# A change to a kernel

A Trainium2 kernel in Tile. Each change is traced through the code before it is run; then its result is given, and at the end why.

## The inputs

From the reference program:

~~~python
D_MODEL = 1024
BATCH = 1
SEQ = 512
DEPTH = 2
D_MIX = D_MODEL
CONV_W = D_MIX // 4
CONV_K = 31
POOL_W = D_MIX // 4
POOL_WINDOWS = (2, 4, 8, 16)
POOL_G = 4
POOL_GW = POOL_W // POOL_G
HEAD_DIM = 64
ATTN_W = D_MIX // 2
N_HEADS = ATTN_W // HEAD_DIM
IDX_HEADS = 4
IDX_DIM = 64
TOPK_MAX = 256
Q_BLOCK = 128
ROPE_THETA = 10000.0
PLE_DIM = 256
EPS = 1e-6
SPLITS = (CONV_W, CONV_W, CONV_W,
          POOL_W, POOL_W,
          ATTN_W, ATTN_W, ATTN_W, ATTN_W,
          IDX_HEADS * IDX_DIM, IDX_DIM, IDX_HEADS)
D_IN = 3 * CONV_W + 2 * POOL_W + 4 * ATTN_W + IDX_HEADS * IDX_DIM + IDX_DIM + IDX_HEADS
N_META = 16
H_A = 4
QK_NOPE = 128
QK_ROPE = 64
V_DIM = 128
Q_LORA = 256
KV_LORA = 128
H_B = 8
N_B = 64
RW = H_B * N_B
DECAY_LORA = 64
AAA_LORA = 64
GATE_LORA = 128
VRES_LORA = 32
RWKV_GN_EPS = 64e-5
MIX = H_A * V_DIM + RW
MLA_COLS = Q_LORA + KV_LORA + QK_ROPE
RWKV_COLS = 3 * RW + 2 * DECAY_LORA + 2 * AAA_LORA + GATE_LORA
IN_COLS = MLA_COLS + RWKV_COLS
def setup_inputs(seed=0):
    out = dict(first_inputs(seed))
    for name, value in second_inputs(seed + 1).items():
        if name != "x":
            out[name + "_2"] = value
    return out
def setup_inputs(seed=0):
    import zlib
    import numpy as np
    out = dict(_drawn_inputs(seed))
    spreads = {}
    factors = {'conv_dw_b': 4.052,
     'conv_ln_b': 8.0,
     'conv_pw_b': 4.11,
     'pool_b': 4.48,
     'mla_q_norm_2': 8.0,
     'mla_kv_norm_2': 4.697,
     'mla_out_norm_2': 6.317,
     'rwkv_w2_2': 4.129,
     'rwkv_k_k_2': 8.0,
     'rwkv_k_a_2': 4.715,
     'rwkv_gn_g_2': 8.0,
     'rwkv_gn_b_2': 8.0,
     'rwkv_v0_2': 3.174,
     'rwkv_v1_2': 2.749,
     'rwkv_v2_2': 2.78,
     'moe_b_group_2': 8.0,
     'moe_b_expert_2': 8.0}
    for name, (base, spread) in spreads.items():
        noise = np.random.default_rng([zlib.crc32(name.encode()), seed]).standard_normal(out[name].shape)
        drawn = base * np.exp(spread * noise) if base else spread * noise
        out[name] = __import__('jax').numpy.asarray(drawn.astype(out[name].dtype))
    for name, factor in factors.items():
        out[name] = (out[name] * factor).astype(out[name].dtype)
    return out
~~~

## The kernel

This version passes the check below. Parts that the changes do not touch are left out, as marked.

~~~python
import math
from contextlib import ExitStack
import numpy as np
import concourse.bass as bass
import concourse.tile as tile
from concourse import mybir
F32 = mybir.dt.float32
F32R = mybir.dt.float32r
I32 = mybir.dt.int32
AF = mybir.ActivationFunctionType
ALU = mybir.AluOpType
AX = mybir.AxisListType
PSUM = bass.MemoryType.PSUM
DRAM = bass.MemoryType.DRAM
D = 1024
S = 512
NM = 16
L2 = 528
HALF = 264
# ... lines 20 to 47 left out
TT = [(0, 16), (16, 128), (144, 128), (272, 128), (400, 128)]
# ... lines 49 to 51 left out
    for t, (t0, n) in enumerate(TT):
# ... lines 53 to 57 left out
def shape_constants2():
# ... lines 59 to 63 left out
    c["ident"] = np.eye(128, dtype=np.float32)
# ... lines 65 to 78 left out
        same = (i[:, None] // (2 * m)) == (i[None, :] // (2 * m))
# ... lines 80 to 84 left out
    for j in range(8):
        c[f"row{j}"] = ((r[:, None] // 8 == r[None, :] // 8) & (r[:, None] % 8 == j)).astype(np.float32)
# ... lines 87 to 116 left out
    P1[_k] = _o
    _o += _n
N_P1 = _o
def cols(v):
    return np.ascontiguousarray(v.reshape(-1, 128).T)
# ... lines 122 to 128 stand in the diff
def pack_p2(x, l):
    p = np.zeros((128, N_P2), np.float32)
    def put(k, v):
        c = cols(np.asarray(v).reshape(-1))
        p[:, P2[k]:P2[k] + c.shape[1]] = c
    for k, n in (("mup", "rwkv_mu_prev"), ("mun", "rwkv_mu_next"), ("w0", "rwkv_w0"), ("a0", "rwkv_a0"), ("k_k", "rwkv_k_k"),
# ... lines 135 to 140 stand in the diff
def pack_p1(x, l):
    b = x["b_in"][l]
    p = np.zeros((128, N_P1), np.float32)
    p[:, P1["b_in"]:P1["b_in"] + 28] = cols(b[:3584])
    p[:68, P1["b_ki"]] = b[3584:3652]
# ... lines 146 to 151 left out
class K:
    def __init__(self, tc, A, es):
        self.tc, self.nc, self.A = tc, tc.nc, A
        self.dr = es.enter_context(tc.tile_pool(name="dr", bufs=1, space=DRAM))
        self.g2 = None
        self.sb = None
        self.n = 0
    def pool(self, es, name, nps=6, nps2=1):
        self.sb = es.enter_context(self.tc.tile_pool(name=name, bufs=1))
        self.pp = es.enter_context(self.tc.tile_pool(name="p" + name, bufs=8, space=PSUM))
        self.nps, self.nps2 = nps, nps2
    def t(self, tag, shape, bufs, dt=F32):
        self.n += 1
        return self.sb.tile(list(shape), dt, tag=tag, name=f"{tag}_{self.n}", bufs=bufs)
    def ps(self):
        self.n += 1
        return self.pp.tile([128, 512], F32, tag="ps", name=f"ps_{self.n}", bufs=self.nps)
    def ps2(self):
        self.n += 1
        return self.pp.tile([128, 2, 512], F32, tag="ps2", name=f"ps2_{self.n}", bufs=self.nps2)
    def w8(self):
        return self.g_tile("w8", [128, 2304], self.NW)
# ... lines 174 to 177 left out
    def sm(self):
        return self.t("sm", [128, 8], 24)
    def c(self, name):
        o, n = self.where[name]
        return self.const[:, o:o + n]
    def constants(self, name, where, n):
        mk = self.t if self.g2 is None else self.g_tile
# ... lines 185 to 195 left out
    def rsq(self, out, src):
        self.nc.gpsimd.tensor_tensor(out, src, self.mhalf[:out.shape[0], :out.shape[1]], op=ALU.pow)
# ... lines 198 to 202 left out
    def evac(self, out, ps, eng="v"):
        if eng == "v":
            self.nc.vector.tensor_copy(out, ps)
        else:
            self.nc.scalar.activation(out, ps, AF.Copy)
# ... lines 208 to 241 left out
    def rms_rstd(self, tiles, eps):
        nc = self.nc
        n = len(tiles)
        ss, rs = self.sm(), self.sm()
# ... lines 246 to 252 left out
        ps = self.ps()
# ... lines 254 to 258 left out
        ps = self.ps()
# ... lines 260 to 273 left out
    def first_layer(self, l, h):
        nc, A = self.nc, self.A
# ... lines 276 to 283 left out
        rs = self.rms_rstd(h, 1e-6)
        grow = self.t("row4", [128, 1024], 1)
        nc.sync.dma_start(grow, A["norm_g"][l:l + 1].to_broadcast([128, 1024]))
        def normed(t):
            nt = self.b4()
            nc.vector.scalar_tensor_tensor(nt, h[t], rs[:, t:t + 1], grow, op0=ALU.mult, op1=ALU.mult)
            return nt
# ... lines 291 to 294 left out
        ps = self.zT(wk, 0, nT, 68)
# ... lines 296 to 387 left out
        def dense():
# ... lines 389 to 406 left out
            for j in range(2):
# ... lines 408 to 422 left out
                for half in range(2):
                    r = slice(half * 64, half * 64 + 64)
                    sm = sums[(2, 4, 8, 16)[2 * j + half]]
# ... lines 426 to 445 left out
            mean = self.a()[:, :S]
            nc.scalar.activation(mean, ps, AF.Copy, scale=1.0 / 256)
            sq = []
# ... lines 449 to 481 left out
        for t in range(4):
            nk = (t + 1) * 128
            for hp in range(4):
                mx, nb, sm, rc = self.sm(), self.sm(), self.sm(), self.sm()
# ... lines 486 to 495 left out
                for i in range(2):
                    nc.scalar.activation(pt[i][:, :nk], pt[i][:, :nk], AF.Exp, bias=nb[:, i:i + 1], scale=0.125,
                                         accum_out=sm[:, i:i + 1])
# ... lines 499 to 502 left out
                    nc.gpsimd.tensor_scalar(dg, self.c("ident"), rc[:, i:i + 1], 1.0, op0=ALU.mult, op1=ALU.mult)
# ... lines 504 to 521 left out
        for _ in fill or ():
# ... lines 523 to 538 left out
        hT = self.transposed(lambda t: h[t])
# ... lines 540 to 542 left out
        for c in range(4):
            wt = self.split_cols(A["ple_gate_w"][l], c * 256, 256)
            for t in range(4):
# ... lines 546 to 549 left out
                for kk in range(8):
                    self.mm3(pg[:, :256], [x[:, kk, t * 128:(t + 1) * 128] for x in hT], [x[:, kk] for x in wt], kk == 0, kk == 7)
                s = self.t("plt", [128, 256], 3)
                nc.scalar.activation(s, pg[:, :256], AF.Tanh, scale=0.5)
# ... lines 554 to 556 left out
    def psa(self, tag, bufs):
        self.n += 1
        return self.pp.tile([128, 512], F32, tag=tag, name=f"{tag}_{self.n}", bufs=bufs)
    def lnexp(self, ps, scale, eps, n):
# ... lines 561 to 563 left out
        nc.scalar.activation(r[:p], ps[:, :n], AF.Ln, scale=scale, bias=self.eps_tiles[eps][:p])
        nc.scalar.activation(r[:p], r[:p], AF.Exp, scale=-0.5)
# ... lines 566 to 578 left out
    NU, NBIG = (12, 12), 21
    nu = 11
    AHEAD = 300
    def u(self):
        return self.t("u", [128, 576], self.nu)
    def big(self):
        return self.t("big", [128, 1152], self.NBIG)
    def gy(self):
        return self.g_tile("gy", [128, 2, L2], 4)
    def g_tile(self, tag, shape, bufs, dt=F32):
        self.n += 1
        return self.g2.tile(list(shape), dt, tag=tag, name=f"{tag}_{self.n}", bufs=bufs)
    def h_tile(self):
        return self.t("h", [128, 1024], 5)
    def row_tile(self):
        return self.t("row", [128, 1024], 2)
    def row(self, src, n=1024):
# ... lines 596 to 633 stand in the diff
        pi = self.t("posi", [128, 512], 1, I32)
        nc.sync.dma_start(pi, self.A["positions"].to_broadcast([128, 512]))
        a, k, m = self.u()[:, :L2], self.u()[:, :L2], self.u()[:, :L2]
        nc.vector.tensor_copy(a[:, NM:], pi)
        nc.vector.tensor_scalar(a[:, NM:], a[:, NM:], float(NM), None, op0=ALU.add)
        nc.vector.tensor_copy(a[:, :NM], self.c("iota32")[:, :NM])
# ... lines 640 to 643 left out
        nc.vector.tensor_scalar(k, k, magic, None, op0=ALU.subtract)
# ... lines 645 to 649 left out
        lim = 3.1415925
        nc.vector.tensor_scalar(k, a, math.pi / 2, None, op0=ALU.add)
        nc.vector.tensor_scalar(m, k, lim, -2 * math.pi, op0=ALU.is_gt, op1=ALU.mult)
        nc.vector.tensor_tensor(k, k, m, op=ALU.add)
        for j, x in enumerate((k, a)):
# ... lines 655 to 674 stand in the diff
            for x in range(2):
                self.nc.tensor.matmul(ps[x][:m, :HALF], a, b[:, x * HALF:(x + 1) * HALF],
                                      start=start and k == 0, stop=stop and k == len(lhs) - 1)
        return ps
    def lnexp2(self, ps, scale, eps, out=None):
        nc = self.nc
        r = self.u()[:, :L2] if out is None else out
        for x in range(2):
            nc.scalar.activation(r[:, x * HALF:(x + 1) * HALF], ps[x][:, :HALF], AF.Ln, scale=scale,
                                 bias=self.eps_tiles[eps])
        nc.scalar.activation(r, r, AF.Exp, scale=-0.5)
        return r
    def pc(self, name, i=0, half=False):
        p = self.ph2 if half else self.pv2
        return p[:, P2[name] + i:P2[name] + i + 1]
    def proj_weights(self, l, tiles):
        wt = self.w8()[:, :2048].rearrange("p (j k c) -> p j k c", j=2, k=8)
        for j, i in enumerate(tiles):
# ... lines 693 to 695 left out
    def proj_tile(self, w, hT):
        return self.halves([w[:, k] for k in range(8)], hT, ps=[self.sc(), self.sc()])
    def sc(self):
        return self.psa("sc", 3)
    def both(self, out, ps):
        self.nc.scalar.activation(out[:, :HALF], ps[0][:, :HALF], AF.Copy)
        self.nc.vector.tensor_copy(out[:, HALF:], ps[1][:, :HALF])
    def shifted(self, i, w, hT):
        nc = self.nc
        ps = self.proj_tile(w, hT)
# ... lines 706 to 708 left out
        nc.vector.scalar_tensor_tensor(u[:, 1:], p[:, :-1], self.pc("mup", i), u[:, 1:], op0=ALU.mult, op1=ALU.add)
        nc.vector.scalar_tensor_tensor(u[:, :-1], p[:, 1:], self.pc("mun", i), u[:, :-1], op0=ALU.mult, op1=ALU.add)
# ... lines 711 to 713 left out
    def fill(self, l, hT, hs, yd, od, tiles):
        nc = self.nc
        att = self.dr.tile([2, 2, 128, L2], F32, tag="att", name=f"att_{l}", bufs=1)
        for i in range(1, 4):
            for xs in ((i, 4 + i), (8 + i,)):
                if xs[0] in self.done:
                    continue
                ws = self.proj_weights(l, [4 + x for x in xs])
                for x, w in zip(xs, ws):
                    self.shifted(x, w, hT)
                    self.done.add(x)
                    yield 7.2
            if i == 1:
                for j in range(2):
                    ws = self.proj_weights(l, [2 * j, 2 * j + 1])
                    for x, w in enumerate(ws):
                        z = self.u()[:, :L2]
                        ps = self.proj_tile(w, hT)
# ... lines 732 to 735 left out
        yield from self.mla(l, yd, 0 not in tiles)
        yield from self.out_parts(l, hs, yd, od, tiles)
    def rope2(self, z, o, cos, sin):
        nc = self.nc
        ps = self.halves([self.c("swap")], [z])
        w = self.u()[:, :L2]
        for x in range(2):
            xs = slice(x * HALF, (x + 1) * HALF)
# ... lines 744 to 746 left out
    def rms_rows(self, tiles, gains, width):
        nc = self.nc
        sq = [self.u()[:, :L2] for _ in tiles]
# ... lines 750 to 755 left out
        nc, A = self.nc, self.A
# ... lines 757 to 794 left out
        for t, (t0, n) in enumerate(TT):
# ... lines 796 to 806 left out
    def mla(self, l, yd, last):
# ... lines 808 to 813 left out
        def scores(h, t):
            t0, n = TT[t]
            ps, o = self.sc(), self.mslot * 160
            self.mslot = (self.mslot + 1) % 3
            qn, kn = qks[h][:, 0], qks[h][:, 1]
# ... lines 819 to 823 left out
            sm, p = self.sm(), self.u()
# ... lines 825 to 834 left out
            nc.gpsimd.tensor_scalar(dg[:n, :n], self.c("ident")[:n, :n], sm[:n, 3:4], 1.0, op0=ALU.mult, op1=ALU.mult)
            return ps, o + 2 * NM, p, dg
        def values(h, t, ps, o, p, dg):
            t0, n = TT[t]
# ... lines 839 to 857 left out
        for i, (h, t) in enumerate(units):
            if t == units[0][1]:
                hc = slice(h * 128, (h + 1) * 128)
                v0, v = self.t("v0", [NM, 128], 2), self.u()[:, :512].rearrange("p (t c) -> p t c", t=4)
# ... lines 862 to 877 left out
            nc.vector.scalar_tensor_tensor(out, out, self.pc("on", h), s, op0=ALU.mult, op1=ALU.mult)
# ... lines 879 to 896 left out
        nc, A = self.nc, self.A
# ... lines 898 to 902 left out
        ps = [self.ps(), self.ps()]
# ... lines 904 to 909 left out
    def mixers(self, l, hT, hs, yd, od, tiles):
        nc = self.nc
        self.rw = self.dr.tile([12, 128, L2], F32, tag="rw", name=f"rw_{l}", bufs=1)
        self.mu0 = self.t("mu0", [128, 15], 1)
        mup, mun = [self.pv2[:, P2[k]:P2[k] + 15] for k in ("mup", "mun")]
        nc.vector.tensor_tensor(self.mu0, mup, mun, op=ALU.add)
        nc.vector.tensor_scalar(self.mu0, self.mu0, -1.0, 1.0, op0=ALU.mult, op1=ALU.add)
        if l == 0:
            self.vfirst = self.dr.tile([4, 128, L2], F32, tag="vfirst", name="vfirst", bufs=1)
        first = (12, 0, 4, 8, 13, 14) if l == 0 else (12, 0, 4, 13, 8, 9, 10, 11, 14)
        low = [None] * 3
        self.side = self.dr.tile([5, 128, L2], F32, tag="side", name=f"side_{l}", bufs=1)
        self.done = set()
        for j in range(0, len(first), 2):
            for i, w in zip(first[j:j + 2], self.proj_weights(l, [4 + x for x in first[j:j + 2]])):
                u = self.shifted(i, w, hT)
# ... lines 926 to 930 left out
                if i == 14:
                    nc.scalar.activation(u, u, AF.Tanh, scale=0.5)
# ... lines 933 to 937 left out
        pairs = [self.rwkv_pair(l, i, low, self.v2, self.vlow, yd) for i in range(4)]
        fill = self.fill(l, hT, hs, yd, od, tiles)
# ... lines 940 to 942 left out
        while fill is not None or any(x != "end" for x in state):
            n += self.RATE
            while fill is not None and (n > 0 or all(x == "end" for x in state)):
                c = next(fill, "end")
                if c is None:
# ... lines 948 to 952 left out
            for i, g in enumerate(pairs):
# ... lines 954 to 961 left out
            self.ended = next((i for i, x in enumerate(state) if x != "end"), 4)
    ORDER = ("wait", "go", "invert", "double", "chain", "end")
    RULES = {"wait": lambda a, b: a in ("invert", "double", "chain", "end") and b in ("chain", "end"),
             "go": lambda a, b: True,
             "invert": lambda a, b: a in ("double", "chain", "end") and b in ("chain", "end"),
# ... lines 967 to 973 stand in the diff
        idc = self.c("ident")
        wl = self.t("wl", [128, 2, 2, 128], 1)
        nc.gpsimd.memset(wl, 0.0)
        for j, k in enumerate(("rwkv_w2", "rwkv_a2")):
# ... lines 978 to 989 left out
        else:
# ... lines 991 to 993 left out
            for x in range(2):
                nc.scalar.activation(t[:, x * HALF:(x + 1) * HALF], ps[x][:, :HALF], AF.Tanh, scale=0.5,
                                     bias=self.pc("v0", i, True))
            nc.vector.tensor_tensor(vf, vf, V, op=ALU.subtract)
# ... lines 998 to 1000 left out
        nc.vector.tensor_scalar(kk, Kk, self.pc("k_k", i), None, op0=ALU.mult)
        nc.scalar.activation(s, kk, AF.Square)
        rs = self.lnexp2(self.halves([self.c("ones64")], [s]), 1.0, 1e-12)
        nc.vector.tensor_tensor(kk, kk, rs, op=ALU.mult)
# ... lines 1005 to 1008 left out
        nc.vector.tensor_scalar(fk, self.pc("k_a", i, True), -1.0, 1.0, op0=ALU.mult, op1=ALU.add)
        Pe = self.t("pe", [128, 9, 2], 2)
        def chunk(x, o):
            if o is None:
                return x[:, :16]
            return x[:, 16:].rearrange("p (c n) -> p c n", n=64)[:, o::2]
        for d in range(2):
# ... lines 1016 to 1019 left out
            for j, (dst, nm) in enumerate(((lw[:, 48:], "w0"), (a, "a0"))):
                ps = self.halves([wl[:, j, d]], [low[j]])
                for x in range(2):
                    nc.scalar.activation(dst[:, x * HALF:(x + 1) * HALF], ps[x][:, :HALF], AF.Tanh, scale=0.5,
                                         bias=self.pc(nm, d * 4 + i, True))
# ... lines 1025 to 1031 left out
            nc.gpsimd.tensor_tensor(lw, c, lw, op=ALU.subtract)
            nc.scalar.activation(P, c, AF.Exp)
            nc.scalar.activation(c, c, AF.Exp, scale=-1.0)
            nc.scalar.activation(lw, lw, AF.Exp)
            nc.vector.tensor_scalar(kd, a, self.pc("k_a", i, True), fk, op0=ALU.mult, op1=ALU.add)
# ... lines 1037 to 1060 left out
        ps = self.halves([self.c("ones64")], [bonus])
        for x in range(2):
            xs = slice(x * HALF, (x + 1) * HALF)
# ... lines 1064 to 1067 left out
        ps, p8 = self.ps(), self.ps()
# ... lines 1069 to 1084 left out
        D, E = [self.t(x, [128, 2, 9, 8], 2) for x in ("d8", "e8")]
# ... lines 1086 to 1088 left out
        for d in range(2):
# ... lines 1090 to 1093 left out
            for hh in range(2):
                hs = slice(hh * 64, hh * 64 + 64)
# ... lines 1096 to 1116 left out
            for hh in range(2):
                hs = slice(hh * 64, hh * 64 + 64)
# ... lines 1119 to 1172 left out
        def products(g, left, right):
            ps = self.ps()
            for b in self.blocks(g):
                q, _, o = self.place(*b)
                nc.tensor.matmul(ps[q * 64:q * 64 + 64, o:o + 64], left(*b), right(*b), start=True, stop=True)
            return ps
        def rows(s, hh):
            q = hh if s == 8 else (s + 1) % 2
            return slice(q * 64, q * 64 + 64)
# ... lines 1182 to 1185 left out
        for lev in range(3, 6):
# ... lines 1187 to 1200 left out
            last = lev == 5
# ... lines 1202 to 1218 left out
        pc, py = self.ps(), self.ps()
# ... lines 1220 to 1222 left out
        for s in range(9):
# ... lines 1224 to 1226 left out
            with self.tc.high_priority(offset=self.AHEAD):
                if s:
# ... lines 1229 to 1238 left out
                    else:
                        for d, hh in four:
                            hs = slice(hh * 64, hh * 64 + 64)
# ... lines 1242 to 1250 left out
                for d, hh in four:
                    hs = slice(hh * 64, hh * 64 + 64)
# ... lines 1253 to 1261 left out
                if s == 8:
                    for hh in range(2):
                        hs = slice(hh * 64, hh * 64 + 64)
                        nc.scalar.activation(UV[hs, 8, :, hs], pu[hs, :128].rearrange("p (d n) -> p d n", d=2), AF.Copy, scale=-1.0)
                else:
                    nc.scalar.activation(UV[qs, s].rearrange("p d n -> p (d n)"), pu[qs, :256], AF.Copy, scale=-1.0)
                    for d, hh in four:
                        hs = slice(hh * 64, hh * 64 + 64)
                        nc.tensor.matmul(pH[hs, d * 64:d * 64 + 64], BT[d][:, s, hs], UV[:, s, d, hs], start=True, stop=True)
                    for hh in range(2):
                        hs = slice(hh * 64, hh * 64 + 64)
                        nc.vector.tensor_tensor(Hn[hs, :, hs], Hn[hs, :, hs], pH[hs].rearrange("p (d n) -> p d n", d=2), op=ALU.add)
            for hh in range(2):
                hs = slice(hh * 64, hh * 64 + 64)
# ... lines 1276 to 1283 left out
                if s == 8:
                    mm = [(UV[:, 0, 0, hs], GC[0][:, hh, 0, 48:]), (UV[:, 8, 1, hs], GC[1][:, hh, 8, 48:]),
                          (H[:, 1, hs], kr[1][:, 1, 48:64])]
                    for j, (a, b) in enumerate(mm):
                        nc.tensor.matmul(p0[hs], a, b, start=j == 0, stop=j == 2)
# ... lines 1289 to 1292 left out
        nc.scalar.activation(y[:, :NM], p0, AF.Copy)
        nc.vector.tensor_copy(y[:, NM:], py)
        yield
        ps = self.halves([self.c("ones64")], [y])
        m = self.u()[:, :L2]
        for x in range(2):
            nc.scalar.activation(m[:, x * HALF:(x + 1) * HALF], ps[x][:, :HALF], AF.Copy, scale=1.0 / 64)
        nc.vector.tensor_tensor(y, y, m, op=ALU.subtract)
        nc.scalar.activation(m, y, AF.Square)
        self.lnexp2(self.halves([self.c("ones64")], [m]), 1.0 / 64, 64e-5, m)
        nc.vector.scalar_tensor_tensor(y, y, self.pc("gn_g", i), m, op0=ALU.mult, op1=ALU.mult)
# ... lines 1304 to 1306 left out
        nc.vector.scalar_tensor_tensor(y, y, self.pc("gn_b", i), bonus, op0=ALU.add, op1=ALU.add)
        wg = self.t("wg", [128, 128], 2)
        nc.sync.dma_start(wg, A["rwkv_g2"][l][:, cs])
        ps = self.halves([wg], [gate])
        for x in range(2):
            xs = slice(x * HALF, (x + 1) * HALF)
            nc.vector.tensor_tensor(y[:, xs], ps[x][:, :HALF], y[:, xs], op=ALU.mult)
        nc.sync.dma_start(yd[4 + i], y)
    ALPHA = 4.0 ** 0.25
    def out_parts(self, l, hs, yd, od, tiles):
# ... lines 1317 to 1320 left out
        for j in range(7):
            if j % 2 == 0:
                y = self.gy()
            nc.sync.dma_start(y[:, j % 2], yd[j])
            yT.append(y[:, j % 2])
        for c in range(4):
            wt = self.load_cols(self.A["w_out_2"][l][:896], c * 256, 256, kt=7)
            for t in tiles:
                t0, n = TT[t]
                x = self.u()[:, :256]
                nc.sync.dma_start(x[:n], hs[t0:t0 + n, c * 256:c * 256 + 256])
                ps = self.ps()
                for kk in range(7):
                    nc.tensor.matmul(ps[:n, :256], yT[kk][:, t0:t0 + n], wt[:, kk], start=kk == 0, stop=kk == 6)
                nc.vector.scalar_tensor_tensor(x[:n], x[:n], self.ALPHA, ps[:n, :256], op0=ALU.mult, op1=ALU.add)
                nc.sync.dma_start(od[t0:t0 + n, c * 256:c * 256 + 256], x[:n])
                yield 3.1
    def out_rest(self, l, yd, od, tiles):
        nc, A = self.nc, self.A
        h = [self.h_tile() if t in tiles else None for t in range(5)]
        w = self.rows()
        nc.sync.dma_start(w, A["w_out_2"][l][896:])
        y = self.gy()[:, 0]
        nc.sync.dma_start(y, yd[7])
        for t in tiles:
# ... lines 1346 to 1394 stand in the diff
        def first_of(eq, iota, w, tag):
            v = self.t(tag + "v", [128, 5, w], 1)
            nc.vector.tensor_scalar(v, eq, -1000.0, 1000.0, op0=ALU.mult, op1=ALU.add)
            nc.vector.tensor_tensor(v, v, iota[:, None, :w].to_broadcast([128, 5, w]), op=ALU.add)
# ... lines 1399 to 1401 left out
        def one_hot(ix, iota, w, tag):
            o = self.t(tag, [128, 5, w], 1)
            nc.vector.tensor_tensor(o, iota[:, None, :w].to_broadcast([128, 5, w]), bc(ix, w), op=ALU.is_equal)
# ... lines 1405 to 1408 left out
        nc.vector.tensor_reduce(gm, lg[:, :, :4], axis=AX.X, op=ALU.max)
        nc.vector.tensor_tensor(eq, lg[:, :, :4], bc(gm, 4), op=ALU.is_equal)
        gi = first_of(eq, io8, 4, "gi")
        nc.vector.tensor_tensor(ge, lg[:, :, :4], bc(gm, 4), op=ALU.subtract)
# ... lines 1413 to 1416 left out
        for t in range(5):
            nc.vector.tensor_tensor(el4[:, t], lg[:, t, 4:].rearrange("p (g e) -> p g e", g=4),
                                    gsel[:, t, :, None].to_broadcast([128, 4, 8]), op=ALU.mult)
# ... lines 1420 to 1425 left out
        nc.vector.tensor_tensor(x8, el, bc(m1, 8), op=ALU.subtract)
# ... lines 1427 to 1433 left out
        gt = self.t("gate", [128, 2, 5], 1)
        nc.vector.tensor_tensor(m2, m2, m1, op=ALU.subtract)
        nc.scalar.activation(m2, m2, AF.Exp)
        nc.vector.tensor_tensor(es, es, gs, op=ALU.mult)
        nc.vector.reciprocal(gt[:, 0], es)
        nc.vector.tensor_tensor(gt[:, 1], m2, gt[:, 0], op=ALU.mult)
        OH = self.t("oh2", [128, 2, 5, 32], 1)
        for k, ix in enumerate((i1, i2)):
            e = s5(f"ex{k}")
            nc.vector.scalar_tensor_tensor(e, gi, 8.0, ix, op0=ALU.mult, op1=ALU.add)
            nc.vector.tensor_tensor(OH[:, k], io32[:, None].to_broadcast([128, 5, 32]), bc(e, 32), op=ALU.is_equal)
# ... lines 1445 to 1448 left out
        if tiles[0] == 0:
            nc.tensor.matmul(rank[:, 0], self.c("tri")[:NM], oh[:NM, 0], start=True, stop=True)
# ... lines 1451 to 1453 left out
        if tiles[0] == 0:
            for t in range(1, 5):
                nc.tensor.matmul(rank[:, t], ones[:NM], oh[:NM, 0], start=False, stop=t == 4)
        T = slice(tiles[0], 5)
        nt = len(tiles)
        slots = self.c("slots").rearrange("p (k c t) -> p k c t", k=2, c=2)
        what = self.rows()[:, :640].rearrange("p (k t c e) -> p k t c e", k=2, t=5, c=2)
# ... lines 1461 to 1463 left out
        ohr, pf, rk = self.t("ohr", [128, 2, 5, 32], 1), self.t("pf", [128, 2, 5], 1), self.rows()[:, :640].rearrange("p (k t r) -> p k t r", k=2, t=5)
# ... lines 1465 to 1467 left out
        for k in range(2):
            nc.vector.tensor_tensor(rk[:, k, T], self.c("iota64")[:, None].to_broadcast([128, nt, 64]),
                                    pf[:, k, T, None].to_broadcast([128, nt, 64]), op=ALU.is_equal)
        ps = self.ps()[:, :32].rearrange("p (c j) -> p c j", c=2)
        all_ = [(t, k) for t in tiles for k in range(2)]
        for q in range(2):
            for t, k in all_:
                n = TT[t][1]
                nc.tensor.matmul(ps[q * 64:q * 64 + 64], rk[:n, k, t], what[:n, k, t, :, q::2],
# ... lines 1477 to 1482 stand in the diff
            nc.vector.memset(x, 0.0)
            nc.gpsimd.indirect_dma_start(out=x, out_offset=None, in_=hd[:, :],
                                         in_offset=bass.IndirectOffsetOnAxis(ap=idx[:, j, 0:1], axis=0),
                                         bounds_check=L2 - 1, oob_is_err=False)
            xT = self.t("hTr", [128, 8, 128], 2)
# ... lines 1488 to 1492 left out
                                               in_=y, in_offset=None, bounds_check=2 * L2 - 1, oob_is_err=False)
            for p in prev:
                tc.declare_no_dep(ins.ins, p.ins, reason="other rows")
            prev.append(ins)
# ... lines 1497 to 1515 stand in the diff
        for i, t in enumerate(tiles):
            m = TT[t][1]
            nc.tensor.matmul(ps[:, :32], self.c("ones")[:m], oh[:m, t], start=i == 0, stop=i == len(tiles) - 1)
        cnt, nb, pre = [self.t(x, [128, 32], 1) for x in ("cnt", "nb", "pre")]
        nc.vector.tensor_copy(cnt, ps[:, :32])
        nc.vector.tensor_scalar(nb, cnt, float(self.CAP), None, op0=ALU.is_gt)
        for th in range(self.CAP + 128, L2, 128):
            nc.vector.scalar_tensor_tensor(nb, cnt, float(th), nb, op0=ALU.is_gt, op1=ALU.add)
        nc.vector.tensor_tensor_scan(pre, self.c("ones")[:, :32], nb, 0.0, op0=ALU.mult, op1=ALU.add)
# ... lines 1525 to 1531 left out
        nc.vector.tensor_tensor(more[:, 1:2], self.c("iotap"), more[:, 1:2], op=ALU.subtract)
# ... lines 1533 to 1536 left out
        lst = self.dr.tile([self.EXTRA, 4], I32, tag="lst", name=f"lst_{l}", bufs=1)
        nc.sync.dma_start(lst, mi[:self.EXTRA])
        n = nc.values_load(mi[0:1, 3:4], min_val=0, max_val=self.EXTRA)
        tab = self.dr.tile([ROWS * 32, 2], I32, tag="tab", name=f"tab_{l}", bufs=1)
        tv = tab.rearrange("(r c) two -> c r two", c=32)
        with tc.If(n > 0):
            none = self.t("w8m", [128, 2048], self.W8M)[:, :ROWS // 2].bitcast(I32)
# ... lines 1544 to 1549 left out
            for k in range(2):
                pl, ex = self.sm()[:, :5], self.sm()[:, :5]
                nc.vector.tensor_tensor(OH[:, k], OH[:, k], self.c("iota32")[:, None].to_broadcast([128, 5, 32]), op=ALU.mult)
# ... lines 1553 to 1556 left out
            for t in tiles:
                m = TT[t][1]
                for k in range(2):
# ... lines 1560 to 1562 left out
                    for p in prev:
                        tc.declare_no_dep(ins.ins, p.ins, reason="other rows")
                    prev.append(ins)
            with tc.For_i(0, n, 1) as i:
# ... lines 1567 to 1572 left out
                x = self.rows()
                nc.vector.memset(x, 0.0)
                nc.gpsimd.indirect_dma_start(out=x, out_offset=None, in_=hd[:, :],
# ... lines 1576 to 1603 left out
        ps = self.ps()
        for k in range(2):
            nc.tensor.transpose(ps[:, k * 128:(k + 1) * 128], a[:, k * 128:(k + 1) * 128], self.c("ident"))
# ... lines 1607 to 1617 left out
    W8M = 11
    def rows(self):
        return self.gy().rearrange("p a b -> p (a b)")[:, :1024]
# ... lines 1621 to 1626 left out
    def expert_pair(self, xT, w1, w3, w2):
# ... lines 1628 to 1636 left out
        for n in range(2):
# ... lines 1638 to 1642 left out
            self.evac(y[:, n * 512:n * 512 + 512], ps, "va"[n])
        return y
def host_arrays(x):
# ... lines 1646 to 1653 left out
    a["final_norm_g"] = x["final_norm_g"][None]
    a["meta"] = x["meta_tokens_2"]
# ... lines 1656 to 1663 left out
    for k in ("rwkv_w2", "rwkv_a2"):
        a[k] = x[k + "_2"].reshape(2, 128, 512)
    for k in ("rwkv_g2", "rwkv_v1", "rwkv_v2", "ln1_g", "ln1_b", "ln2_g", "ln2_b", "moe_w1", "moe_w3", "moe_w2"):
        a[k] = x[k + "_2"]
    a["w_in_2"], a["w_out_2"] = w, x["w_out_2"]
    a["moe_wr"] = np.concatenate([x["moe_w_group_2"], x["moe_w_expert_2"]], 2)
    a["moe_br"] = np.concatenate([x["moe_b_group_2"], x["moe_b_expert_2"]], 1)
    return {k: np.ascontiguousarray(v) for k, v in a.items()}
def program(tc, A, out):
    nc = tc.nc
    with ExitStack() as es:
        k = K(tc, A, es)
        with ExitStack() as e1:
            k.pool(e1, "b1", 3, 0)
            h1 = k.first_block()
            fin = k.dr.tile([S, D], F32, tag="fin", name="fin", bufs=1)
            for t in range(4):
                nc.sync.dma_start(fin[t * 128:(t + 1) * 128], h1[t])
        k.g2 = es.enter_context(tc.tile_pool(name="g2", bufs=1))
        k.constants("const2", W2C, CONST2.shape[1])
        with ExitStack() as e2:
            k.pool(e2, "b2")
            h1 = []
            for t in range(4):
# ... lines 1688 to 1715 stand in the diff
    arrays = host_arrays({k: np.asarray(v) for k, v in inputs.items()})
    nc = bacc.Bacc("TRN2", target_bir_lowering=False, num_devices=1)
    A, given = {}, {}
    for name, a in arrays.items():
        A[name] = nc.dram_tensor(f"in_{name}_dram", a.shape, mybir.dt.from_np(a.dtype), kind="ExternalInput").ap()
        given[f"in_{name}_dram"] = a
    out = nc.dram_tensor("out_0_dram", (S, D), F32, kind="ExternalOutput").ap()
# ... lines 1723 to 1725 left out
    return r.results[0]["out_0_dram"].reshape(1, S, D)
~~~

## The check

Each version is built for the chip and then run in the instruction-level simulator with its race detector on. The run must end, and the outputs must be finite and agree with the reference within bounds. A version can fail by a data race, a semaphore race, a deadlock, NaN or inf, wrong values, a read of memory that it has not written, or a refusal by the build. The simulator fills memory that was never written with NaN and refuses most reads of bytes that still belong to an earlier tile. Tile gives a tile its slot at its first write; tiles of one tag take their slots in the order in which the code first writes them, while other ready work may be reordered; a deadlock over slots is found when the kernel is built.

## Change 1, to the kernel above

~~~diff
--- before.py
+++ after.py
@@ -122,7 +122,7 @@
 P2 = {}
 _o = 0
 for _k, _n in (("mup", 15), ("mun", 15), ("w0", 8), ("a0", 8), ("k_k", 4), ("k_a", 4), ("r_k", 4), ("gn_g", 4),
-               ("gn_b", 4), ("v0", 4), ("qn", 2), ("kvn", 1), ("on", 4)):
+               ("gn_b", 4), ("v0", 4), ("qn", 2), ("kvn", 1), ("on", 4), ("n1g", 8), ("n1b", 8), ("ng", 8), ("nb", 8)):
     P2[_k] = _o
     _o += _n
 N_P2 = _o
@@ -135,6 +135,9 @@
                  ("k_a", "rwkv_k_a"), ("r_k", "rwkv_r_k"), ("gn_g", "rwkv_gn_g"), ("gn_b", "rwkv_gn_b"),
                  ("qn", "mla_q_norm"), ("kvn", "mla_kv_norm"), ("on", "mla_out_norm")):
         put(k, x[n + "_2"][l])
+    for k in "gb":
+        put("n1" + k, x[f"ln1_{k}_2"][l])
+        put("n" + k, x[f"ln2_{k}_2"][l - 1] if l else x[f"emb_ln_{k}_2"])
     if l:
         put("v0", x["rwkv_v0_2"][l - 1])
     return p
@@ -596,38 +599,42 @@
         r = self.row_tile()
         self.nc.sync.dma_start(r[:, :n], src.to_broadcast([128, n]))
         return r
-    LAST = (2, 4)
-    def layer_norm(self, x, n, g, b, last=False):
-        nc = self.nc
-        st, mv, rs = self.t("bnst", [128, 12], 3), self.sm(), self.sm()
-        for i in range(2):
-            nc.vector.bn_stats(st[:n, 6 * i:6 * i + 6], x[:n, 512 * i:512 * i + 512])
-        nc.vector.bn_aggr(mv[:n, :2], st[:n].rearrange("p (a b) -> p a b", a=2))
-        nc.gpsimd.tensor_scalar(rs[:n, :1], mv[:n, 1:2], 1.0, 1e-5, op0=ALU.mult, op1=ALU.add)
-        self.rsq(rs[:n, 1:2], rs[:n, :1])
-        nc.vector.scalar_tensor_tensor(x[:n], x[:n], mv[:n, :1], g[:n], op0=ALU.subtract, op1=ALU.mult)
-        if last:
-            nc.vector.scalar_tensor_tensor(x[:n], x[:n], rs[:n, 1:2], b[:n], op0=ALU.mult, op1=ALU.add)
-        else:
-            nc.scalar.activation(x[:n], x[:n], AF.Copy, scale=rs[:n, 1:2])
-            nc.gpsimd.tensor_tensor(x[:n], x[:n], b[:n], op=ALU.add)
+    def normed(self, q, x, n, st):
+        nc = self.nc
+        mean, sq, va, rs = [st[:n, i:i + 1] for i in range(2, 6)]
+        nc.vector.tensor_scalar(mean, st[:n, 0:1], st[:n, 1:2], -1.0 / D, op0=ALU.add, op1=ALU.mult)
+        nc.scalar.activation(q[:n], x[:n], AF.Square, bias=mean, accum_out=sq)
+        nc.gpsimd.tensor_scalar(va, sq, 1.0 / D, 1e-5, op0=ALU.mult, op1=ALU.add)
+        self.rsq(rs, va)
+        nc.vector.tensor_scalar(q[:n], x[:n], mean, rs, op0=ALU.add, op1=ALU.mult)
+    def scaled(self, out, q, n, g, b, fast=False):
+        nc = self.nc
+        nc.vector.tensor_tensor(out[:n], q[:n], g[:n], op=ALU.mult)
+        (nc.vector if fast else nc.gpsimd).tensor_tensor(out[:n], out[:n], b[:n], op=ALU.add)
     def embed(self, h1):
         nc, A = self.nc, self.A
-        fg = self.row(A["final_norm_g"])
+        fg = self.t("fg", [128, D], 1)
+        nc.sync.dma_start(fg, A["final_norm_g"].to_broadcast([128, D]))
         rs = self.rms_rstd(h1, 1e-6)
-        h = [self.h_tile() for _ in TT]
-        nc.sync.dma_start(h[0][:NM], A["meta"])
-        for t in range(4):
-            nc.vector.scalar_tensor_tensor(h[t + 1], h1[t], rs[:, t:t + 1], fg, op0=ALU.mult, op1=ALU.mult)
         g, b = self.row(A["emb_g"]), self.row(A["emb_b"])
+        hT, hs = self.hT_tiles(), self.rows_in_dram(0)
         for t, (t0, n) in enumerate(TT):
-            self.layer_norm(h[t], n, g, b, t in self.LAST)
-        return h
-    def spill(self, h, j):
-        hs = self.dr.tile([L2, D], F32, tag=f"hs{j}", name=f"hs{j}", bufs=1)
-        for t, (t0, n) in enumerate(TT):
-            self.nc.sync.dma_start(hs[t0:t0 + n], h[t][:n])
-        return hs
+            x, q, st = self.t("h", [128, 1024], 3), self.t("q", [128, 1024], 3), self.sm()
+            nc.vector.memset(st[:, :2], 0.0)
+            if t:
+                nc.vector.scalar_tensor_tensor(x, h1[t - 1], rs[:, t - 1:t], fg, op0=ALU.mult, op1=ALU.mult, accum_out=st[:, 0:1])
+            else:
+                nc.sync.dma_start(x[:n], A["meta"])
+                nc.scalar.activation(q[:n], x[:n], AF.Copy, accum_out=st[:n, 0:1])
+            self.normed(q, x, n, st)
+            self.transposed2(hT, q, t)
+            self.scaled(x, q, n, g, b)
+            nc.sync.dma_start(hs[t0:t0 + n], x[:n])
+        return [hT[k // 2][:, k % 2] for k in range(8)], hs
+    def rows_in_dram(self, j):
+        return self.dr.tile([L2, D], F32, tag=f"hs{j}", name=f"hs{j}", bufs=1)
+    def hT_tiles(self):
+        return [self.gy() for _ in range(4)]
     def angles(self):
         nc = self.nc
         self.csd = self.dr.tile([2, 128, L2], F32, tag="csd", name="csd", bufs=1)
@@ -655,20 +662,21 @@
             nc.vector.tensor_scalar(x, x, lim, -lim, op0=ALU.min, op1=ALU.max)
             nc.scalar.activation(x, x, AF.Sin)
             nc.sync.dma_start(self.csd[j], x)
-    def transposed2(self, h, tiles=range(5)):
-        nc = self.nc
-        hT = [self.gy() for _ in range(4)]
-        for t in tiles:
-            t0, n = TT[t]
-            for g in range(2):
-                ps = self.ps()
-                for k in range(4):
-                    nc.tensor.transpose(ps[:, k * n:(k + 1) * n], h[t][:n, (4 * g + k) * 128:(4 * g + k + 1) * 128],
-                                        self.c("ident")[:n, :n])
-                for j in range(2):
-                    self.evac(hT[2 * g + j][:, :, t0:t0 + n],
-                              ps[:, 2 * j * n:(2 * j + 2) * n].rearrange("p (k c) -> p k c", k=2), "va"[j])
-        return [hT[k // 2][:, k % 2] for k in range(8)]
+    def transposed2(self, hT, q, t):
+        nc = self.nc
+        t0, n = TT[t]
+        for g in range(2):
+            ps = self.ps()
+            for k in range(4):
+                nc.tensor.transpose(ps[:, k * n:(k + 1) * n], q[:n, (4 * g + k) * 128:(4 * g + k + 1) * 128],
+                                    self.c("ident")[:n, :n])
+            for k in range(4):
+                i = 4 * g + k
+                o, z = hT[i // 2][:, i % 2, t0:t0 + n], ps[:, k * n:(k + 1) * n]
+                if k % 2:
+                    nc.scalar.activation(o, z, AF.Identity, scale=self.pc("ng", i), bias=self.pc("nb", i))
+                else:
+                    nc.vector.tensor_scalar(o, z, self.pc("ng", i), self.pc("nb", i), op0=ALU.mult, op1=ALU.add)
     def halves(self, lhs, rhs, m=128, start=True, stop=True, ps=None):
         ps = ps or [self.ps(), self.ps()]
         for k, (a, b) in enumerate(zip(lhs, rhs)):
@@ -967,7 +975,7 @@
              "double": lambda a, b: a in ("chain", "end") and b == "end",
              "chain": lambda a, b: True}
     PS = (4, 0)
-    RATE = 3.4
+    RATE = 3.8
     def rwkv_pair(self, l, i, low, v2, vlow, yd):
         nc, A = self.nc, self.A
         cs = slice(i * 128, (i + 1) * 128)
@@ -1346,49 +1354,58 @@
             t0, n = TT[t]
             nc.sync.dma_start(h[t][:n], od[t0:t0 + n])
         g, b = self.row(A["ln1_g"][l:l + 1]), self.row(A["ln1_b"][l:l + 1])
+        wr, wg = self.t("wr", [128, 8, 36], 1), self.t("wrg", [128, 8, 36], 1)
+        nc.sync.dma_start(wr, A["moe_wr"][l].rearrange("(k p) c -> p k c", p=128))
+        br = self.t("br", [128, 2], 1)
+        nc.sync.dma_start(br[:36, 0:1], A["moe_br"][l].rearrange("(c o) -> c o", o=1))
+        gain = self.pv2[:, P2["n1g"]:P2["n1g"] + 8]
+        nc.gpsimd.tensor_tensor(wg, wr, gain[:, :, None].to_broadcast([128, 8, 36]), op=ALU.mult)
+        ps = self.ps()
+        for k in range(8):
+            nc.tensor.matmul(ps[:36, :1], wr[:, k], self.pc("n1b", k), start=k == 0, stop=k == 7)
+        nc.vector.tensor_tensor(br[:36, 1:2], br[:36, 0:1], ps[:36, :1], op=ALU.add)
+        lg = self.t("lg", [128, 5, 36], 1)
+        nc.gpsimd.memset(lg, 0.0)
+        hd = self.dr.tile([L2, D], F32, tag="hd", name=f"hd_{l}", bufs=1)
         for t in tiles:
             t0, n = TT[t]
+            st, q = self.sm(), self.rows()
             for x in range(2):
                 ps, xs = self.ps(), slice(x * 512, x * 512 + 512)
                 nc.tensor.matmul(ps[:n], y[:, t0:t0 + n], w[:, xs], start=True, stop=True)
-                nc.vector.tensor_tensor(h[t][:n, xs], h[t][:n, xs], ps[:n], op=ALU.add)
-            self.layer_norm(h[t], n, g, b, t in self.LAST)
-        return h
-    def second_params(self, l):
-        nc = self.nc
-        self.nu = self.NU[l]
+                nc.vector.scalar_tensor_tensor(h[t][:n, xs], ps[:n], 1.0, h[t][:n, xs], op0=ALU.mult, op1=ALU.add,
+                                               accum_out=st[:n, x:x + 1])
+            self.normed(q, h[t], n, st)
+            hT = self.t("hTr", [128, 8, 128], 2)
+            for g4 in range(2):
+                ps = self.ps()
+                for k in range(4):
+                    nc.tensor.transpose(ps[:, k * n:(k + 1) * n], q[:n, (4 * g4 + k) * 128:(4 * g4 + k + 1) * 128],
+                                        self.c("ident")[:n, :n])
+                self.evac(hT[:, 4 * g4:4 * g4 + 4, :n], ps[:, :4 * n].rearrange("p (k c) -> p k c", k=4), "va"[g4])
+            ps = self.ps()
+            for k in range(8):
+                nc.tensor.matmul(ps[:36, :n], wg[:, k], hT[:, k, :n], start=k == 0, stop=k == 7)
+            lT = self.t("lgT", [36, 128], 2)
+            nc.scalar.activation(lT[:, :n], ps[:36, :n], AF.Identity, bias=br[:36, 1:2])
+            nc.tensor.transpose(ps[:n, 256:292], lT[:, :n], self.c("ident")[:36, :36])
+            nc.vector.tensor_copy(lg[:n, t], ps[:n, 256:292])
+            self.scaled(h[t], q, n, g, b)
+            nc.sync.dma_start(hd[t0:t0 + n], h[t][:n])
+        if tiles[0]:
+            nc.sync.dma_start(hd[:NM], h[1][:NM])
+        return h, hd, lg
+    def next_params(self, l):
+        nc = self.nc
         self.pv2 = self.g_tile("pv2", [128, N_P2], 2)
         self.ph2 = self.g_tile("ph2", [128, N_P2], 2)
         nc.sync.dma_start(self.pv2, self.A["p2"][l])
         nc.vector.tensor_scalar(self.ph2, self.pv2, 0.5, None, op0=ALU.mult)
     CAP = 64
     EXTRA = 16
-    def moe(self, l, h, tiles):
+    def moe(self, l, h, hd, lg, tiles, out=None):
         nc, tc, A = self.nc, self.tc, self.A
-        alpha = self.ALPHA
-        hd = self.dr.tile([L2, D], F32, tag="hd", name=f"hd_{l}", bufs=1)
         zd = self.dr.tile([2 * L2, D], F32, tag="zd", name=f"zd_{l}", bufs=1)
-        for t, (t0, n) in enumerate(TT):
-            nc.sync.dma_start(hd[t0:t0 + n], h[t if t in tiles else 1][:n])
-        wr = self.t("wr", [128, 8, 36], 1)
-        nc.sync.dma_start(wr, A["moe_wr"][l].rearrange("(k p) c -> p k c", p=128))
-        br = self.t("br", [128, 36], 1)
-        nc.sync.dma_start(br, A["moe_br"][l:l + 1].to_broadcast([128, 36]))
-        lg = self.t("lg", [128, 5, 36], 1)
-        nc.gpsimd.memset(lg, 0.0)
-        for t in tiles:
-            t0, n = TT[t]
-            hT = self.t("hTr", [128, 8, 128], 2)
-            for g in range(2):
-                ps = self.ps()
-                for k in range(4):
-                    nc.tensor.transpose(ps[:, k * n:(k + 1) * n], h[t][:n, (4 * g + k) * 128:(4 * g + k + 1) * 128],
-                                        self.c("ident")[:n, :n])
-                self.evac(hT[:, 4 * g:4 * g + 4, :n], ps[:, :4 * n].rearrange("p (k c) -> p k c", k=4), "va"[g])
-            ps = self.ps()
-            for k in range(8):
-                nc.tensor.matmul(ps[:n, :36], hT[:, k, :n], wr[:, k], start=k == 0, stop=k == 7)
-            nc.vector.tensor_tensor(lg[:n, t], ps[:n, :36], br[:n], op=ALU.add)
         s5 = lambda tag: self.t(tag, [128, 5], 1)
         def bc(x, *sh):
             return x[:, :, None].to_broadcast([128, 5, *sh]) if len(sh) == 1 else x[:, :, :, None].to_broadcast([128, 5, *sh])
@@ -1477,6 +1494,8 @@
                                  start=(t, k) == all_[0], stop=(t, k) == all_[-1])
         idx = self.t("idx", [128, 16, 2], 1, I32)
         nc.vector.tensor_scalar(idx.rearrange("p j c -> p c j"), ps, float(NOROW), None, op0=ALU.add)
+        for t in tiles:
+            nc.scalar.activation(h[t][:TT[t][1]], h[t][:TT[t][1]], AF.Copy, scale=self.ALPHA)
         prev = []
         for j in range(16):
             x = self.rows()
@@ -1497,19 +1516,25 @@
         self.overflow(l, oh, OH, pf, hd, zd, tiles)
         g, b = self.row(A["ln2_g"][l:l + 1]), self.row(A["ln2_b"][l:l + 1])
         zv = zd.rearrange("(t k) d -> t (k d)", k=2)
+        if out is None:
+            hT, hs = self.hT_tiles(), self.rows_in_dram(1)
+            self.next_params(l + 1)
         for t in tiles:
             t0, n = TT[t]
-            z = self.t("w8m", [128, 2048], self.W8M)
+            z, st = self.t("w8m", [128, 2048], self.W8M), self.sm()
             nc.sync.dma_start(z[:n], zv[t0:t0 + n])
-            nc.scalar.activation(h[t][:n], h[t][:n], AF.Copy, scale=alpha)
+            nc.vector.memset(st[:, :2], 0.0)
             for k in range(2):
-                zk = z[:n, k * D:(k + 1) * D]
-                if k and t % 2:
-                    nc.scalar.activation(zk, zk, AF.Copy, scale=gt[:n, k, t:t + 1])
-                    nc.gpsimd.tensor_tensor(h[t][:n], h[t][:n], zk, op=ALU.add)
-                else:
-                    nc.vector.scalar_tensor_tensor(h[t][:n], zk, gt[:n, k, t:t + 1], h[t][:n], op0=ALU.mult, op1=ALU.add)
-            self.layer_norm(h[t], n, g, b, t in self.LAST)
+                nc.vector.scalar_tensor_tensor(h[t][:n], z[:n, k * D:(k + 1) * D], gt[:n, k, t:t + 1], h[t][:n],
+                                               op0=ALU.mult, op1=ALU.add, **(dict(accum_out=st[:n, 0:1]) if k else {}))
+            q = z[:, :D]
+            self.normed(q, h[t], n, st)
+            if out is None:
+                self.transposed2(hT, q, t)
+            self.scaled(h[t], q, n, g, b, t == 4)
+            nc.sync.dma_start((out if out is not None else hs)[t0 - (NM if out is not None else 0):][:n], h[t][:n])
+        if out is None:
+            return [hT[k // 2][:, k % 2] for k in range(8)], hs
     def overflow(self, l, oh, OH, pf, hd, zd, tiles):
         nc, tc, A = self.nc, self.tc, self.A
         ps = self.ps()
@@ -1688,28 +1713,24 @@
                 x = k.b4()
                 nc.sync.dma_start(x, fin[t * 128:(t + 1) * 128])
                 h1.append(x)
-            h = k.embed(h1)
-            hT = k.transposed2(h)
-            hs = k.spill(h, 0)
+            k.next_params(0)
+            hT, hs = k.embed(h1)
             k.angles()
         for l in range(2):
             last = l == 1
             tiles = list(range(1 if last else 0, 5))
             with ExitStack() as e2:
                 k.pool(e2, f"a{l}", *k.PS)
-                k.second_params(l)
+                k.nu = k.NU[l]
                 yd = k.dr.tile([8, 128, L2], F32, tag="yd", name=f"yd_{l}", bufs=1)
                 od = k.dr.tile([L2, D], F32, tag="od", name=f"od_{l}", bufs=1)
                 k.mixers(l, hT, hs, yd, od, tiles)
             with ExitStack() as e2:
                 k.pool(e2, f"m{l}")
-                h = k.out_rest(l, yd, od, tiles)
-                k.moe(l, h, tiles)
+                h, hd, lg = k.out_rest(l, yd, od, tiles)
+                r = k.moe(l, h, hd, lg, tiles, out if last else None)
                 if not last:
-                    hT = k.transposed2(h)
-                    hs = k.spill(h, 1)
-        for t in range(4):
-            nc.sync.dma_start(out[t * 128:(t + 1) * 128], h[t + 1])
+                    hT, hs = r
 def kernel(**inputs):
     import concourse.bacc as bacc
     from concourse.bass_utils import run_bass_kernel_spmd
~~~

### Trace

1. The hunks, in order.
 - P2 gains n1g, n1b, ng, nb (32 columns, 77 to 109). pack_p2 fills them.
 - layer_norm becomes `normed` plus `scaled`. embed uses tags "fg", "h" (3), "q" (3) and writes hT and hs itself. spill becomes `rows_in_dram`.
 - transposed2 works per tile, with gain and bias applied at PSUM evacuation.
 - RATE goes from 3.4 to 3.8.
 - out_rest takes over the router (wr, wrg, br, lgT, lg) and hd. second_params becomes next_params.
 - moe scales h early, and its tail normalises, transposes and stores.
 - program is rewired.

2. P2 columns. The old sum is 15+15+8+8+5·4 (k_k, k_a, r_k, gn_g, gn_b)+4+2+1+4 = 77. Each `put` of a 1024-vector yields `cols` of shape [128, 8], matching the declared 8. For l=0, ng/nb come from `emb_ln_*_2`; for l=1 from `ln2[l-1]`, layer 0's closing norm. The definition of the emb_ln input and of A["emb_g"] stands in left-out lines, so the spelling of that key cannot be tested.

3. Who writes pv2 before `self.pc("ng", i)` is read? `k.next_params(0)` runs before `k.embed(h1)`, and g2 is entered before b2. In moe of layer 0, `self.next_params(l + 1)` runs before the tail loop, so transposed2 reads ln2[0] gains. out_rest reads n1g/n1b before that swap, so ln1[l] is the layer's own. Layer 1 passes `out`, so no params index 2 is requested. Two slots each for pv2 and ph2 hold both layers. The removed `self.nu = self.NU[l]` reappears as `k.nu = k.NU[l]` ahead of mixers. Closed.

4. `normed` arithmetic. mean = (st0 + st1)·(-1/D) is the negative mean. Square with bias=mean gives (x-μ)², summed into sq. va = sq/D + 1e-5, then pow -0.5 through `rsq`. q = (x + mean)·rs. The sign agrees in both uses. st[:, 2:6] fits the [128, 8] tile. The pointer scalars are fp32 with the same dtype.

5. Are the accumulator outputs read from unwritten bytes? sq is never zeroed, and out_rest does not zero st[:, 0:2]. The Trainium skill's VectorE page describes an accumulator read as an instruction with no inputs and the accumulator as its output, so the old memory is not an operand. Its ScalarE tables page describes the sum as formed in the engine's accumulator. In embed and the moe tail `nc.vector.memset(st[:, :2], 0.0)` covers column 1, which nothing else writes there. In out_rest x=0 and x=1 write both columns. In embed op1 is mult; a row sum is needed, and the printed lines do not show the builder's reduction op for `accum_out`. That is a residual doubt, not a finding.

6. embed by hand. t=0: n=16, x[:16] arrives from meta, ACT Copy writes q[:16] and st0; then normed overwrites q. t=1: x = h1[0]·rs[:,0:1]·fg, with all 128 rows written. t=4: h1[3]. With three slots for h and q, tile 3 waits for tile 0's store and scaled; neither depends on a later tile. fg has its own tag, so the two "row" slots hold only g and b. No cycle.

7. transposed2. t=0: k·n reaches 64 columns; n=128 fills 512 columns, one bank. Odd k goes to ACT, even k to DVE, each reading a slice of one bank. The Trainium skill's PSUM page says two engines on the same bank and quadrant collide even at disjoint columns; the per-bank dependency tracking serialises them. i=4g+k selects hT[i//2][:, i%2], matching the returned `hT[k // 2][:, k % 2]`. Columns 0-15, 16-143, …, 400-527 cover 528. Identity with pointer scale and bias is within ACTIVATE's form.

8. gy slots in out_rest: 4. w and y live through the loop, and each tile takes `q = self.rows()`, also gy. Does the third q wait on w? Slots come from the free pool at first write, so w and y keep two slots and the q tiles share the other two. q of tile t is last read by `scaled` of tile t, which needs no later q. The four gy tiles of out_parts end with its matmuls, before this. In the moe tail, hT_tiles needs all four: hT[0], hT[1] at g=0, hT[2], hT[3] at g=1. `what`, `rk`, the gathered x and overflow's rows have their last reads earlier in the text. No hold-and-wait appears.

9. Router algebra. (q·g+b)@wr + br = q@(g·wr) + b@wr + br. wg[:, k] is [128, 36] and hT[:, k, :n] is [128, n], so ps[:36, :n]. The n1b matmul gives [36, 1], added to br column 0. br[:36] is loaded by DMA and only those rows are read. lT is [36, 128]; the transpose yields [n, 36] into columns 256-291 of the same bank, disjoint from 0-127. That transpose waits for lT, hence for ACT's read, and its accumulation group is already finished. The DVE copy follows it. lg is zeroed first, so tile 0 of the last layer and rows 16-127 of tile 0 are finite. Rounding differs slightly, so a near tie could route differently; nothing shows one.

10. `scalar_tensor_tensor(h, ps, 1.0, h)` has one PSUM input, legal. gpsimd touches only SBUF in the wg product, `scaled` and va.

11. hd. All tiles store h after `scaled`. For the last layer `hd[:NM]` comes from h[1][:16], as before. The early `Copy, scale=self.ALPHA` on h is a write after the hd DMA reads; the tile dependency orders it. Expert rows are gathered from hd, unscaled. The shown code uses h next only in the tail. The removed local `alpha` has no remaining use in the printed lines.

12. moe tail. h += z·gate for k=0,1; k=1 supplies the sum. q = z[:, :D] is overwritten by Square only after both reads, ordered through mean and through tile tracking. Output offset: t=1 gives 0, t=4 gives 400-16=384, ending at 512. For l=0 hs takes t0 directly. `r` is None only for the last layer, where it is not unpacked. h is stored with ln2 applied, which is what out_parts scales by ALPHA as its residual.

13. Space. pv2/ph2 add 4·128 = 512 bytes; m adds wrg 1152 and lgT 1024, less br and bnst savings. The total needs left-out constants (NW, const2), so it cannot be formed; growth is about 2.4 KiB at most in phase m.

14. RATE 3.8 changes only how often fill is advanced against the pairs. Fill's handling of None and the state rules are unchanged; the order of "u" first writes shifts with 12 slots. The controlling lines are left out, so a slot cycle is neither shown nor excluded.

15. Weighing. No certain fault was found. The riskiest new access is the q rotation through gy beside live w and y, closed by allocation from freed slots and by q's last read in `scaled`. Residual risks are a slot cycle from the new rate, space, and the unseen emb_ln name. The forecast is a pass.

Verdict before the run: it passes the check (chance of passing: 80 in 100).

### Result

The version passed the check.

## Why change 1 passed

A near version deadlocked:

~~~text
DeadlockException: Deadlock detected!
Tile row_1335_6767 (needed by I-6768, InstDMACopy from kernel.py::600) is waiting for a slot of tag 'row' of pool 'b2' (bufs=2); all of that tag's slots are held by row_1327_6751, row_1334_6765.
Tile h_1355_6868 (needed by I-6872, InstTensorScalarPtr from kernel.py::624) is waiting for a slot of tag 'h' of pool 'b2' (bufs=3); all of that tag's slots are held by h_1340_6774, h_1345_6806, h_1350_6837.
Tile w8_1397_7138 (needed by I-7139, InstDMACopy from kernel.py::701) is waiting for a slot of tag 'w8' of pool 'g2' (bufs=3); all of that tag's slots are held by w8_1370_6971, w8_1379_7026, w8_1388_7081.
[cut]
~~~

From that version to this one:

~~~diff
--- before.py
+++ after.py
@@ -614,5 +614,6 @@
     def embed(self, h1):
         nc, A = self.nc, self.A
-        fg = self.row(A["final_norm_g"])
+        fg = self.t("fg", [128, D], 1)
+        nc.sync.dma_start(fg, A["final_norm_g"].to_broadcast([128, D]))
         rs = self.rms_rstd(h1, 1e-6)
         g, b = self.row(A["emb_g"]), self.row(A["emb_b"])
~~~

The `row` tag was the tightest place: `row_tile` gives it `bufs` 2. Three long-lived row tiles would be needed if the final-norm gain also came from `self.row`: fg, g and b. All three stay live across embed's tile loop. fg is read for t=1 to 4 by `nc.vector.scalar_tensor_tensor(x, h1[t - 1], rs[:, t - 1:t], fg, ...)`, while g and b are read by `self.scaled(x, q, n, g, b)` from t=0. The first write of b would wait for fg's release, which follows t=4; but t=0's `scaled` needs b, and x cannot rotate through three `h` slots until it has run.

The message shows this: `row_1335_6767` waits while `row_1327_6751` and `row_1334_6765` hold both slots, and the fourth `h` tile waits behind three. The first number in each name is the counter `self.n`: 1334 and 1335 are consecutive, as g and b are in the code, and 1327 comes before the tiles of `rms_rstd`, as fg does. So b waits while fg and g hold both slots. The `w8` line is likely downstream.

`fg = self.t("fg", [128, D], 1)` takes fg out of the tag, leaving two row tiles for two slots. In the earlier kernel the same `self.row` call was harmless: fg's last reads came in a loop before any use of g or b. The deciding rule, slots held until a tile's last access, comes from the code's `bufs` and the message. Tile finds it while building.

On a chip. No chip run of this version is shown, and a pass in the simulator leaves that open.

The trace in hindsight. Step 6 decided it: "fg has its own tag, so the two "row" slots hold only g and b. No cycle." It is right, though it does not spell out that merging the fg loop into the store loop is what makes three live rows. Step 15 ranks the gy rotation as riskiest instead; the near version broke at `row`. The numbers are 46 old columns up to a0 and 77 in all, 109 with the new four, and about 2.4 KiB for wrg, lgT and the wider parameters, less the savings on br and bnst. The pass settles the doubts over the `accum_out` sum (step 5), near ties (9), space (13) and the new rate (14), in the simulator. Steps 2, 13 and 14 rested partly on left-out lines.

To carry over. When two loops are merged so that a tile stays live through the later one, count the tiles of its tag that are live together against the tag's `bufs`.
